# A change to a kernel

A Trainium2 kernel in raw Bass. Each change is traced through the code before it is run; then its result is given, and at the end why.

## The inputs

From the reference program:

~~~python
D_MODEL = 1024
BATCH = 1
SEQ = 256
DEPTH = 2
DEC_BATCH = 8
DEC_SEQ = 4
PAST_LEN = 2048
PAGE_SIZE = 128
RET_HEADS = 8
RET_DK = 64
RET_DV = 128
GLA_HEADS = 4
GLA_DK = 128
GLA_DV = 256
GLA_GATE_RANK = 16
GLA_GATE_NORM = 16.0
RWKV_HEADS = 16
RWKV_HD = 64
RWKV_W = RWKV_HEADS * RWKV_HD
RWKV_DECAY_RANK = 64
RWKV_A_RANK = 64
RWKV_GATE_RANK = 128
RWKV_GN_EPS = 64e-5
D_FF = 2816
N_EXPERTS = 8
TOP_K = 2
N_BRANCH = 3
CHUNK = 64
ROPE_BASE = 10000.0
EPS = 1e-6
RET_PROJ = 2 * RET_HEADS * RET_DK + 2 * RET_HEADS * RET_DV
GLA_PROJ = 2 * GLA_HEADS * GLA_DK + 2 * GLA_HEADS * GLA_DV + GLA_GATE_RANK
RWKV_PROJ = 3 * RWKV_W + RWKV_DECAY_RANK + RWKV_A_RANK + RWKV_GATE_RANK
MERGE_COLS = N_BRANCH * D_MODEL
IN_COLS = RET_PROJ + GLA_PROJ + RWKV_PROJ + MERGE_COLS
kernel_name = 'hybrid_retention_rwkv7_gla_decoder_step'
~~~

The reference program's inputs, by name, type and shape:

~~~text
x_prompt: float32 [1, 256, 1024]
x_sample: float32 [8, 4, 1024]
state_ret: float32 [2, 8, 8, 64, 128]
state_gla: float32 [2, 8, 4, 128, 256]
state_rwkv: float32 [2, 8, 16, 64, 64]
state_shift: float32 [2, 8, 3328]
norm_mix: float32 [2, 1024]
norm_ffn: float32 [2, 1024]
w_in: float32 [2, 1024, 12560]
gla_gk_up: float32 [2, 16, 512]
gla_gk_bias: float32 [2, 512]
gla_norm_w: float32 [2, 256]
rwkv_mu: float32 [2, 3328]
rwkv_w0: float32 [2, 1024]
rwkv_w_up: float32 [2, 64, 1024]
rwkv_a0: float32 [2, 1024]
rwkv_a_up: float32 [2, 64, 1024]
rwkv_g_up: float32 [2, 128, 1024]
rwkv_kk_scale: float32 [2, 1024]
rwkv_ka: float32 [2, 1024]
rwkv_rk: float32 [2, 16, 64]
rwkv_ln_w: float32 [2, 1024]
rwkv_ln_b: float32 [2, 1024]
w_branch: float32 [2, 3, 1024, 1024]
w_out: float32 [2, 1024, 1024]
ffn_w1: float32 [1, 1024, 2816]
ffn_w3: float32 [1, 1024, 2816]
ffn_w2: float32 [1, 2816, 1024]
moe_router: float32 [1, 1024, 8]
moe_w1: float32 [1, 8, 1024, 2816]
moe_w3: float32 [1, 8, 1024, 2816]
moe_w2: float32 [1, 8, 2816, 1024]
norm_final: float32 [1024]
~~~

## The kernel

This version passes the check below. Parts that the changes do not touch are left out, as marked.

~~~python
from contextlib import ExitStack, contextmanager
import numpy as np
import concourse.bass as bass
from concourse import mybir
F32 = mybir.dt.float32
U32 = mybir.dt.uint32
U8 = mybir.dt.uint8
ALU = mybir.AluOpType
ACT = mybir.ActivationFunctionType
D = 1024
DEPTH = 2
NP = 256
NB, NT = 8, 4
NS = NB * NT
T = NP + NS
TILE = 128
PAST = 2048
KT = D // 128
RET_H, RET_DK, RET_DV = 8, 64, 128
GLA_H, GLA_DK, GLA_DV, GLA_RANK = 4, 128, 256, 16
RW_H, RW_HD = 16, 64
RW_COLS = 3328
NLORA = 2
RW_SLABS = RW_COLS // 128
FF = 2816
FT = FF // 128
NE = 8
# ... lines 28 to 31 left out
EPS = 1e-6
GN_EPS = 64e-5
KAPPA = float(np.exp(-0.5))
RING = 8
SIDE_BEGUN = 6
WORK = 16032
# ... lines 38 to 51 left out
    return sum(g for g, n in STREAM[:p] if place < n)
UP_SLABS = 2 * FT
DOWN_SLABS = 24
HALF = T // 2
PAIRS_UP, PAIRS_DOWN = KT // 2, FT // 2
FF_SLABS = UP_SLABS + DOWN_SLABS
V_MIX, V_FFN, V_GKB, V_GNW, V_MU, V_W0, V_A0, V_KKS, V_KA, V_RK, V_LNW, V_LNB, NV = (
# ... lines 59 to 61 left out
GT = NS // 2
UP = NP + GT + CH
LEVELS64 = LEVELS[:-1]
def constants():
# ... lines 66 to 70 left out
    c["eps"] = np.tile(np.array([EPS, 1e-12, GN_EPS, 0.0]), (128, 1))
# ... lines 72 to 114 left out
    off, at = 0, {}
    for k, v in c.items():
        at[k] = (off, v.shape[1])
# ... lines 118 to 127 left out
    first, first_x, second = m[0][rows, :CH], m[0].T[rows, :CH], m[1][rows, :CH]
    m += [x[rows, :CH] for x in m[:len(LEVELS64)]] + [x.T[rows, :CH] for x in m[:len(LEVELS64)]]
    m += [first_x, first_x, first_x & sample, (first & sample)[:, :GT], (second & sample)[:, :GT]]
    row, tok = rows[:, None], np.arange(GT)[None, :]
# ... lines 132 to 147 left out
        sig = Signals(nc, name)
        with nc.Block() as block:
            yield block, sig
def rep(ap, axis, n):
    shape = list(ap.shape)
    return ap.unsqueeze(axis).to_broadcast(shape[:axis] + [n] + shape[axis:])
def wide(ap, n):
    return ap.to_broadcast(list(ap.shape[:-1]) + [n])
def build(nc, xT_in, w_mix, w_lora, w_rank, w_gkup, vec_in, vecf_in, router_in, w_ff, s_ret, s_gla, s_rw,
# ... lines 157 to 159 left out
    xT = sb("xT", [128, KT, T])
    hT = sb("hT", [128, KT, T])
    merged = sb("merged", [128, KT, T])
    proj = sb("proj", [128, 24, T])
    y_ret = sb("y_ret", [128, KT, T])
    y_gla = sb("y_gla", [128, KT, T])
    ring = sb("ring", [128, RING, KT, 128])
    lora_w = sb("lora_w", [128, KT, 272])
    gkup = sb("gkup", [16, 512])
    vec = sb("vec", [128, NV])
# ... lines 170 to 175 left out
    work = sb("work", [128, WORK])
    psum = nc.alloc_psum_tensor("psum", [128, 8 * 512], F32)
    bank = [psum[:, 512 * i:512 * i + 512] for i in range(8)]
# ... lines 179 to 181 left out
    ident, ones, headones, eye64 = cst("ident"), cst("ones"), cst("headones"), cst("eye64")
    headmean = cst("headmean")
    eps, tiny, gn_eps = (cst("eps")[:, i:i + 1] for i in range(3))
# ... lines 185 to 196 left out
    def settle(eng):
        eng.sem_inc(settled, 1)
    def grant(eng, *sems, by=1):
        for sem in sems:
            eng.sem_inc(sem, by)
    class Work:
        def __init__(self, region=None):
            self.at, self.region = 0, work[:, :] if region is None else region
        def __call__(self, *dims):
            n = int(np.prod(dims))
            assert self.at + n <= self.region.shape[1], (self.at, n)
            ap = self.region[:, self.at:self.at + n]
            self.at += n
            if len(dims) == 1:
                return ap
            names = [f"d{i}" for i in range(len(dims))]
            return ap.rearrange(f"p ({' '.join(names)}) -> p {' '.join(names)}", **dict(zip(names, dims)))
# ... lines 214 to 222 left out
    class Between:
# ... lines 224 to 235 left out
        def __call__(self, n, narrow=False):
            self.narrow = narrow
            for _ in range(n):
                next(self.products, None)
    settled = nc.alloc_semaphore(name="settled")
# ... lines 241 to 246 stand in the diff
            w = Work()
            self.cum, self.shin, self.shout = w(4, T), w(RW_SLABS, NB), w(RW_SLABS, 1 + NB)
            self.end = w.at
    slab_in = [nc.alloc_semaphore(name=f"slab_in{s}") for s in range(RING)]
    slab_done = nc.alloc_semaphore(name="slab_done")
    rank_in = [nc.alloc_semaphore(name=f"rank_in{s}") for s in range(2)]
    wr = lora_w[:, :, :].rearrange("p k n -> p (k n)")[:, 0:512].rearrange("p (s n) -> p s n", s=2)
    def rw_slab(n):
        if n in RW_ORDER[0]:
            return merged[:, 2 + RW_ORDER[0].index(n), :]
# ... lines 257 to 267 left out
    def load_first_group(sp, p, start=0):
        before = STREAM[p - 1][1] if p else 0
# ... lines 270 to 282 left out
    def load_ff_slab(sp, e, j, s, done, n=KT):
# ... lines 284 to 296 left out
    FIRST, MIDDLE, LAST_TWO = bank[0:6:3], bank[1:6:3], bank[2:6:3]
    def flat(ap):
        return ap.rearrange("p n t -> p (n t)")
    def sum_tiles(region, n, blocks):
        return (region[:, i, 0:128 * blocks].rearrange("p (k m) -> p k m", m=128) for i in range(n))
    def block_group(out, weights, x, ready=lambda k: None):
        for k in range(PAIRS_UP):
# ... lines 304 to 310 stand in the diff
        block_group(x[:, 2 * HALF:3 * HALF], a1[:, 0:4], h[:, 0:4, 0:HALF], lambda k: ready(k))
        block_group(x[:, 0:HALF], a1[:, 4:8], h[:, 4:8, 0:HALF], lambda k: ready(k + 4))
        pe.wait_ge(sig("wsum"), 4 * q + 3)
# ... lines 314 to 319 stand in the diff
        block_group(y[:, HALF:2 * HALF], s3, t3).then_inc(sig("middle_ps"), 1)
        pe.wait_ge(sig("wsum"), 4 * q + 4)
        block_group(z[:, 0:HALF], s4, h[:, 4:8, HALF:T])
        block_group(z[:, HALF:2 * HALF], a2[:, 4:8], t4).then_inc(slab_done, 2)
    def weight_sums(eng, op, sig, n, sums, blocks):
        (a11, a12), (a21, a22) = blocks
        s1, s2, s3, s4 = sums
        op.tensor_tensor(s1, a21, a22, ALU.add).then_inc(sig("wsum"), 1)
        op.tensor_tensor(s3, a11, a21, ALU.subtract).then_inc(sig("wsum"), 1)
        eng.wait_ge(sig("wsum"), 4 * n + 1)
        op.tensor_tensor(s2, s1, a11, ALU.subtract).then_inc(sig("wsum"), 1)
        eng.wait_ge(sig("wsum"), 4 * n + 3)
        op.tensor_tensor(s4, a12, s2, ALU.subtract).then_inc(sig("wsum"), 1)
    def activation_sums(dve, sig, n, out, lo, hi):
        t1, t2, t3, t4 = (out[:, i] for i in range(4))
        b11, b12, b21, b22 = lo[:, :, 0:HALF], lo[:, :, HALF:T], hi[:, :, 0:HALF], hi[:, :, HALF:T]
        nc.vector.tensor_tensor(t1, b12, b11, ALU.subtract).then_inc(sig("xsum"), 1)
        dve.wait_ge(sig("xsum"), n + 1)
        nc.vector.tensor_tensor(t2, b22, t1, ALU.subtract).then_inc(sig("xsum"), 1)
        nc.vector.tensor_tensor(t3, b22, b12, ALU.subtract).then_inc(sig("xsum"), 1)
        dve.wait_ge(sig("xsum"), n + 2)
        nc.vector.tensor_tensor(t4, b21, t2, ALU.subtract).then_inc(sig("xsum"), 1)
    def combine(dve, sig, q, done, c, first):
        two = lambda b: b[:, 0:2 * HALF].rearrange("p (n t) -> p n t", n=2)
        dve.wait_ge(sig("first"), q + 1)
        nc.vector.tensor_tensor(c[:, 0:5:4, :], two(FIRST[q % 2]), rep(first, 1, 2), ALU.add).then_inc(sig("u2"), 1)
        dve.wait_ge(sig("u2"), q + 1)
        dve.wait_ge(sig("middle_ps"), q + 1)
        nc.vector.tensor_tensor(c[:, 5:7, :], two(MIDDLE[q % 2]), rep(c[:, 4, :], 1, 2), ALU.add).then_inc(sig("u34"), 1)
        dve.wait_ge(sig("u34"), q + 1)
# ... lines 350 to 355 stand in the diff
        nc.scalar.activation(tail[:, :, 1:], ps[:, SAMPLE].rearrange("p (b t) -> p b t", t=NT), ACT.Copy)
        nc.scalar.activation(tail[:, :, 0:1], kept.shin[:, slab, :].unsqueeze(2), ACT.Copy)
        nc.scalar.activation(kept.shout[:, slab, 0:1], ps[:, NP - 1:NP], ACT.Copy)
        return nc.scalar.activation(kept.shout[:, slab, 1:1 + NB], ps[:, NP + NT - 1:T:NT], ACT.Copy)
    def mix_row(dve, sig, n, row, step, mu, out):
        nc.vector.tensor_tensor(step[:, 0:ROW - 1], row[:, 0:ROW - 1], row[:, 1:ROW],
                                ALU.subtract).then_inc(sig("step"), 1)
        dve.wait_ge(sig("step"), n + 1)
        nc.vector.scalar_tensor_tensor(out=out[:, 0:NP], in0=step[:, 0:NP], scalar=mu,
                                       in1=row[:, 1:1 + NP], op0=ALU.mult, op1=ALU.add)
        tail = slice(1 + NP, ROW)
        nc.vector.scalar_tensor_tensor(
# ... lines 368 to 370 left out
            op0=ALU.mult, op1=ALU.add).then_inc(sig("mixed"), 1)
# ... lines 372 to 374 left out
    def retention(nc, block, sig, layer, projected):
        w = Work()
        w.at = Kept().end
# ... lines 378 to 386 left out
        o, osq, lnv, rs = w(2, T), w(2, T), w(2, T), w(2, T)
# ... lines 388 to 393 left out
        PAIRS = RET_H // 2
        @block.sync
        def _(sp):
            def pair(i, load_next):
                sp.wait_ge(sig("stored"), i * 32 + 32)
                sp.dma_start(st, s_ret[layer, i]).then_inc(sig("state"), 16)
                sp.wait_ge(sig("fin"), i + 1)
                sp.dma_start(ret_p[layer, i], fin).then_inc(sig("stored"), 16)
                sp.wait_ge(sig("stS"), i * 2 + 2)
                sp.dma_start(ret_s[layer, i], st).then_inc(sig("stored"), 16)
                load_next()
# ... lines 405 to 408 left out
            sp.wait_ge(sig("stored"), PAIRS * 32 + 32)
        @block.tensor
        def _(pe):
            pe.wait_ge(projected("evacuated"), 4)
            pe.wait_ge(projected("taken"), 11)
# ... lines 414 to 490 left out
        def _(act):
            grant(act, sig("evac"), by=2)
            with act.Fori(0, PAIRS) as i:
                def evacuate(j):
                    act.wait_ge(slab_done, i * 6 + (slabs_before(layer, S_GLA) + j + 1))
                    settle(act)
                    nc.scalar.activation(proj[:, slabs_of_head(i)[j], :], B[6 + j % 2][:, 0:T],
                                         ACT.Silu if j >= 4 else ACT.Copy,
                                         scale=1.0 if j else GLA_DK ** -0.5).then_inc(sig("evac"), 1)
# ... lines 500 to 523 left out
                nc.scalar.activation(rs, lnv, ACT.Exp, scale=-0.5).then_inc(sig("rs"), 1)
# ... lines 525 to 528 left out
        def _(dve):
            grant(dve, sig("y"))
            with dve.Fori(0, PAIRS) as i:
# ... lines 532 to 568 left out
                dve.wait_ge(sig("rs"), i + 1)
                nc.vector.tensor_tensor(c1, o, rs, ALU.mult).then_inc(sig("on"), 1)
# ... lines 571 to 574 left out
    def gated_linear(nc, block, sig, layer, retained):
        w = Work()
        kept = Kept()
        w.at, cum = kept.end, kept.cum
# ... lines 579 to 586 left out
        o, osq, lnv, rs = w(2, T), w(2, T), w(T), w(T)
        row, step = w(2, ROW), w(2, ROW)
# ... lines 589 to 605 left out
        def _(sp):
# ... lines 607 to 628 left out
            sp.wait_ge(sig("row"), RW_SLABS)
            sp.dma_start(shift_out[layer], kept.shout).then_inc(sig("stored"), 16)
            sp.wait_ge(sig("stored"), GLA_H * 32 + 16)
        @block.tensor
        def _(pe):
            mm, transpose = nc.tensor.matmul, nc.tensor.transpose
            rw = Between([(lambda n=n: (pe.wait_ge(sig("row"), n + 1), slab_arrived(pe, S_RW, n // 6, n % 6)),
# ... lines 636 to 725 left out
            pe.wait_ge(sig("row"), GLA_H * 6 + 1)
# ... lines 727 to 729 left out
        def _(act):
            ac, cp = nc.scalar.activation, ACT.Copy
            def factors(i, L):
# ... lines 733 to 736 left out
                ac(f[:, :, 1, :], d[:, :, 1, :], ACT.Exp).then_inc(sig("fac"), 1)
# ... lines 738 to 800 left out
        def _(dve):
            tt, stt, pred = nc.vector.tensor_tensor, nc.vector.scalar_tensor_tensor, nc.vector.copy_predicated
# ... lines 803 to 915 left out
    def rwkv(nc, block, sig, layer):
# ... lines 917 to 938 left out
        o, oc, osq, lnv, rs = w(T), w(T), w(T), w(T), w(T)
# ... lines 940 to 965 left out
        def window(g, first=0):
# ... lines 967 to 1280 left out
        def _(act):
            cp = ACT.Copy
            def ac(out, in_, func, **kw):
                return nc.scalar.activation(out, in_, func, **kw)
            def sigmoids(i):
# ... lines 1286 to 1291 left out
                ac(a, LORA_A[:, 0:T], ACT.Sigmoid, bias=vec[:, V_A0 + i:V_A0 + i + 1]).then_inc(sig("sw"), 1)
# ... lines 1293 to 1300 left out
            def key_scale(i):
                nc.scalar.preload_act_table_set("natural_log_exp_and_others")
                act.wait_ge(sig("kk_ps"), i + 1)
                ac(lnk, P1[:, 0:T], ACT.Ln, bias=tiny).then_inc(sig("lnk"), 1)
                act.wait_ge(sig("lnk"), i + 1)
                ac(rsk, lnk, ACT.Exp, scale=-0.5).then_inc(sig("rsk"), 1)
            def decays(i):
# ... lines 1308 to 1310 left out
                ac(e_ex, dex, ACT.Exp, scale=-KAPPA).then_inc(sig("e"), 1)
                ac(eend, dend, ACT.Exp, scale=-KAPPA).then_inc(sig("eend"), 1)
# ... lines 1313 to 1316 left out
                ac(d[:, 4:], cum[:, NP + NT - 1:T:NT], ACT.Exp, scale=-KAPPA).then_inc(sig("ec"), 1)
# ... lines 1318 to 1338 left out
            def squares(i):
                act.wait_ge(sig("oc"), i + 1)
                ac(osq, oc, ACT.Square).then_inc(sig("osq"), 1)
            def rstd(i):
                act.wait_ge(sig("var_ps"), i + 1)
                ac(lnv, E[:, 0:T], ACT.Ln, bias=gn_eps).then_inc(sig("lnv"), 1)
                act.wait_ge(sig("lnv"), i + 1)
                ac(rs, lnv, ACT.Exp, scale=-0.5).then_inc(sig("rs"), 1)
# ... lines 1347 to 1382 left out
        def _(dve):
            tt, stt, ts = nc.vector.tensor_tensor, nc.vector.scalar_tensor_tensor, nc.vector.tensor_scalar
# ... lines 1385 to 1432 left out
            def decayed_states(i):
# ... lines 1434 to 1439 left out
                tt(dgm, rep(eye64, 1, 3), wide(edec[i % 2][:, 1:4].unsqueeze(2), CH), ALU.mult).then_inc(sig("dgm"), 1)
# ... lines 1441 to 1445 left out
            def clear_inverse(i):
                copy(X, rep(eye64, 1, 6))
                copy(XT, rep(eye64, 1, 6)).then_inc(sig("eye"), 1)
            def start_inverse(i):
                dve.wait_ge(sig("X_init_ps"), i + 1)
                dve.wait_ge(sig("eye"), i + 1)
                pred(by_head(X), rep(first_mask, 2, 2), SCORES2[:, :, 0:3 * CH].rearrange("p h (c s) -> p c h s", c=3)).then_inc(sig("X"), 1)
                pred(Po, rep(sample_mask[3], 1, 2), SCORES2[:, :, 3 * CH + GT:3 * CH + 2 * GT]).then_inc(sig("Po"), 1)
# ... lines 1454 to 1456 left out
                pred(Po, rep(sample_mask[4], 1, 2), SCORES2[:, :, 3 * CH + 3 * GT:4 * CH]).then_inc(sig("Ps"), 1)
                dve.wait_ge(sig("A_ps"), i + 1)
                pred(by_head(XT[:, 0:4]), rep(rep(mask64(1), 1, 2), 1, 2), score_units(0, 0)).then_inc(sig("XT"), 1)
            def mask_scores(i):
                tt(by_head(bPb[:, :, 1]), score_units(0, 1), rep(rep(cst("causal64"), 1, 2), 1, 2), ALU.mult)
                tt(PkPr.rearrange("p (c h) m s -> p c h (m s)", h=2),
                   SCORES[:, :, 2 * 128:4 * 128].rearrange("p h (c x) -> p c h x", c=2),
                   rep(rep(cst("strict_causal64"), 1, 2), 1, 2), ALU.mult).then_inc(sig("Pk"), 1)
            def level(i, n):
# ... lines 1466 to 1470 left out
                pred(XT[:, 0:4], rep(mask64(LEVELS64[n + 1]), 1, 4), u(W[:, NP:2 * NP], 4)).then_inc(sig("X"), 1)
# ... lines 1472 to 1475 left out
            def side_gate(i):
                dve.wait_ge(slab_done, i * 4 + (slabs_before(layer, S_SIDE) + 3))
                tt(merged[:, i, :], SIDE_BANK[0][:, 0:T], gate[:, 0, :], ALU.mult).then_inc(sig("side_used"), 1)
# ... lines 1479 to 1502 left out
            def final_state(i):
# ... lines 1504 to 1507 left out
                dve.sem_inc(sig("S"), 1)
# ... lines 1509 to 1515 left out
            def norm(i):
                dve.wait_ge(sig("rs"), i + 1)
# ... lines 1518 to 1528 left out
            copy(Po, rep(eye64[:, GT:2 * GT], 1, 2)).then_inc(sig("padded"), 1)
# ... lines 1530 to 1591 left out
    def mix_out(nc, block, sig, layer, delta):
        w = Work()
        gate, part, sq = w(4, T), w(2, T), w(2, T)
        lnv, rs = w(T), w(T)
        act1, hid = w(2, T), w(FT, T)
        wsum = w(2, 4, PAIRS_UP * 128)
        def down_sums(n):
            return wsum[:, n // 2 % 2].rearrange("p i m -> p (i m)")[:, 1024 * (n % 2):1024 * (n % 2) + 1024].rearrange(
                "p (i m) -> p i m", i=4)
        spare = Work(y_gla[:, :, :].rearrange("p k t -> p (k t)"))
        quad, first_product = spare(2, 7, HALF), spare(2, HALF)
        xsum_up = Work(y_ret[:, :, :].rearrange("p k t -> p (k t)"))(4, PAIRS_UP, HALF)
        xsum_down = Work(proj[:, :, :].rearrange("p k t -> p (k t)"))(4, PAIRS_DOWN, HALF)
        SUM, OUT, LG = bank[7], bank[4:7], bank[0]
        dense = layer == 0
        FF0 = slabs_before(layer, len(STREAM))
        @block.sync
        def _(sp):
            load_group(sp, S_RW_OUT, 1)
            load_first_group(sp, S_OUT)
# ... lines 1612 to 1623 stand in the diff
        @block.tensor
        def _(pe):
            def logits(k):
                if k == 0:
                    pe.wait_ge(sig("router"), 1)
                pe.wait_ge(sig("mixed"), k + 1)
                last = nc.tensor.matmul(LG[0:NE, 0:T], router[:, k, :], xT[:, k, :], start=(k == 0), stop=(k == KT - 1))
# ... lines 1631 to 1645 left out
            for s in range(RING):
                slab_arrived(pe, S_OUT, 0, s)
                if s >= 3:
                    pe.wait_ge(sig("mixed"), s - 2)
                for k in range(KT):
                    if s == 0:
                        pe.wait_ge(sig("merged"), k + 1)
# ... lines 1653 to 1657 left out
            pe.wait_ge(sig("summed"), KT - 1)
# ... lines 1659 to 1662 left out
            nc.tensor.matmul(SUM[:, 0:T], ones, sq[:, 1, :], start=False, stop=True).then_inc(sig("sum"), 1)
# ... lines 1664 to 1666 left out
            if dense:
                for f in range(FT):
                    for n in (2 * f, 2 * f + 1):
                        arrived(pe, n % RING, n // RING)
                    if f >= 2:
                        pe.wait_ge(sig("taken"), f - 1)
                    seven_products(pe, sig, f, ring[:, 2 * f % RING], ring[:, (2 * f + 1) % RING],
                                   sum_tiles(wsum[:, f % 2], 4, 4), xsum_up, hT,
                                   lambda k: f == 0 and pe.wait_ge(sig("normed"), k + 1))
                for n in range(DOWN_SLABS):
# ... lines 1677 to 1683 left out
                    if begin:
                        pe.wait_ge(sig("taken"), q - 1)
                    if n < 6:
                        pe.wait_ge(sig("product"), pairs[-1] + PAIRS_DOWN + 1)
                        pe.wait_ge(sig("xsum"), 4 * n + 8)
                    for k, p in enumerate(pairs):
# ... lines 1690 to 1692 left out
                        in_halves(x[:, 2 * HALF:3 * HALF], blocks[:, 0, k], lo[:, 0:HALF], opens, False)
                        in_halves(x[:, 0:HALF], blocks[:, 1, k], hi[:, 0:HALF], False, False)
                        if k == 0:
                            pe.wait_ge(sig("wsum"), 4 * (FT + n) + 3)
                        last = in_halves(x[:, HALF:2 * HALF], s2[:, k], t2, False, closes)
                        if closes:
                            last.then_inc(sig("first_ps"), 1)
                        in_halves(y[:, 0:HALF], s1[:, k], t1, opens, False)
                        last = in_halves(y[:, HALF:2 * HALF], s3[:, k], t3, False, closes)
                        if closes:
                            last.then_inc(sig("middle_ps"), 1)
                        if k == 0:
                            pe.wait_ge(sig("wsum"), 4 * (FT + n) + 4)
# ... lines 1706 to 1711 stand in the diff
            def square(n):
                act.wait_ge(sig("mixed"), n + 1)
                if n % KT >= 2:
                    act.wait_ge(sig("summed"), n - 1 - n // KT)
                ac(sq[:, n % 2, :], xT[:, n % KT, :], ACT.Square).then_inc(sig("square"), 1)
            for m in range(KT):
# ... lines 1718 to 1721 left out
                ps = bank[6 + n] if n < OUT_EARLY else bank[n % 4]
# ... lines 1723 to 1726 left out
            act.wait_ge(sig("sum"), 1)
            ac(lnv, SUM[:, 0:T], ACT.Ln, scale=1.0 / D, bias=eps).then_inc(sig("lnv"), 1)
            act.wait_ge(sig("lnv"), 1)
            ac(rs, lnv, ACT.Exp, scale=-0.5).then_inc(sig("rs"), 1)
            if dense:
                for q in range(FT + KT // 2):
# ... lines 1733 to 1735 left out
                    ac(first_product[:, q % 2, :], FIRST[q % 2][:, 2 * HALF:3 * HALF], ACT.Copy).then_inc(sig("first"), 1)
                    if q < FT:
                        act.wait_ge(sig("outer"), q + 1)
                        if q >= 2:
                            act.wait_ge(sig("product"), q - 1)
                        ac(act1[:, q % 2, :], quad[:, q % 2, 0:2, :].rearrange("p n t -> p (n t)"),
                           ACT.Silu).then_inc(sig("silu"), 1)
# ... lines 1743 to 1748 stand in the diff
            def add_slab(n, src):
                tt(xT[:, n % KT, :], xT[:, n % KT, :], src, ALU.add).then_inc(sig("mixed"), 1)
            def add_square(n):
                dve.wait_ge(sig("square"), n + 1)
                if n % KT == 0:
                    nc.vector.tensor_copy(sqacc, sq[:, n % 2, :]).then_inc(sig("summed"), 1)
                else:
                    dve.wait_ge(sig("summed"), n - n // KT)
                    tt(sqacc, sqacc, sq[:, n % 2, :], ALU.add).then_inc(sig("summed"), 1)
            if not dense:
                tt(router[:, :, :], router[:, :, :], wide(vec[:, V_FFN:V_FFN + KT].unsqueeze(2), NE),
                   ALU.mult).then_inc(sig("router"), 1)
            for m in range(KT):
# ... lines 1762 to 1764 left out
                tt(part[:, m % 2, :], bank[n % 4][:, 0:T], gate[:, m % 4, :], ALU.mult).then_inc(sig("part"), 1)
                dve.wait_ge(sig("part"), m + 1)
                tt(merged[:, m, :], merged[:, m, :], part[:, m % 2, :], ALU.add).then_inc(sig("merged"), 1)
# ... lines 1768 to 1772 left out
            def up_weight_sums(f):
# ... lines 1774 to 1777 left out
                a1, a2 = ring[:, 2 * f % RING], ring[:, (2 * f + 1) % RING]
                weight_sums(dve, nc.vector, sig, f, sum_tiles(wsum[:, f % 2], 4, 4),
                            ((a1[:, 0:4], a1[:, 4:8]), (a2[:, 0:4], a2[:, 4:8])))
            def down_weight_sums(n):
                j = UP_SLABS + n
                arrived(dve, j % RING, j // RING)
                dve.wait_ge(slab_done, FF0 + UP_SLABS + (n - 3 if n >= 4 else n // 2 * 2 - 2))
                c = len(down_pairs(j))
                b = ring[:, j % RING, 0:4 * c, :].rearrange("p (b k) m -> p b k m", b=4)
                weight_sums(dve, nc.vector, sig, FT + n, sum_tiles(down_sums(n), 4, c), ((b[:, 0], b[:, 1]), (b[:, 2], b[:, 3])))
            def add_pair(q):
                c = quad[:, (FT + q) % 2]
                combine(dve, sig, FT + q, FF0 + UP_SLABS + 6 * q + 6, c, first_product[:, (FT + q) % 2, :])
# ... lines 1791 to 1796 stand in the diff
            if dense:
                up_weight_sums(0)
                dve.wait_ge(sig("rs"), 1)
                for k in range(KT):
                    stt(out=hT[:, k, :], in0=xT[:, k, :], scalar=vec[:, V_FFN + k:V_FFN + k + 1], in1=rs, op0=ALU.mult,
                        op1=ALU.mult).then_inc(sig("normed"), 1)
                dve.wait_ge(sig("normed"), KT)
                activation_sums(dve, sig, 0, xsum_up, hT[:, 0:4, :], hT[:, 4:8, :])
                for f in range(FT):
                    if f + 1 < FT:
# ... lines 1807 to 1812 left out
                    dve.wait_ge(sig("taken"), f + 1)
# ... lines 1814 to 1816 left out
                    if done > 0 and (done % 2 == 0 or f == FT - 1):
                        n = (done - 1) // 2
                        pairs = down_pairs(UP_SLABS + n)
                        dve.wait_ge(sig("product"), f + 1)
                        activation_sums(dve, sig, 4 * n + 4, xsum_down[:, :, pairs[0]:pairs[-1] + 1, :],
                                        hid[:, pairs[0]:pairs[-1] + 1, :],
                                        hid[:, pairs[0] + PAIRS_DOWN:pairs[-1] + PAIRS_DOWN + 1, :])
                for n in range(2, DOWN_SLABS):
                    down_weight_sums(n)
                    if n % 6 == 2 and n > 6:
                        add_pair(n // 6 - 1)
                    if n % 6 == 4 and n > 6:
# ... lines 1829 to 1834 stand in the diff
        w.at = 10 * T
        htok, htok2 = w(2, D), w(2, 128)
        slot, base, gate2, weight = w(2, 3), w(2, 3), w(2, 3), w(3)
        lgn = w(T)
        lg, best, pick8 = w(3, NE), w(3, NE), w(3, NE).bitcast(U32)
# ... lines 1840 to 1842 left out
        total, npass, more, end, first = w(NE), w(NE), w(NE), w(NE), w(NE)
        before, ctlf = w(MAXP, NE), w(MAXP + 1)
# ... lines 1845 to 1849 left out
        lnv = w(T)
# ... lines 1851 to 1854 left out
        LG, LT, RANK = bank[0], bank[1], bank[0][:, 0:4 * NE]
        HG, SC, DOWN, SUM = bank[4:8], bank[1], bank[2:4], bank[0]
# ... lines 1857 to 1869 left out
        def _(sp):
# ... lines 1871 to 1876 left out
            def load_down(p, e, d):
                if d >= DRING:
                    sp.wait_ge(slab_done, count(p, FF_SLABS, FF0 + UP_SLABS + d - DRING + 1))
# ... lines 1880 to 1882 left out
                sp.dma_start(down_ring[:, d % DRING, 0:n], w_ff[e, UP_SLABS + d, :, 0:n]).then_inc(down_in[d % DRING], 16)
# ... lines 1884 to 1908 left out
            for k in range(0, KT, 2):
                sp.wait_ge(sig("normed"), k + 2)
                sp.dma_start(yT_out[:, k:k + 2, :], hT[:, k:k + 2, :]).then_inc(sig("stored"), 16)
# ... lines 1912 to 1918 left out
        def _(pe):
# ... lines 1920 to 1944 left out
            def ranks():
# ... lines 1946 to 1952 left out
                mm(RANK[:, 3 * NE:4 * NE], ones[0:NS], member[0:NS, 4, :], start=False, stop=True).then_inc(sig("rank"), 1)
# ... lines 1954 to 1971 left out
            def up(p, n, turn):
# ... lines 1973 to 1977 left out
                pe.wait_ge(sig("w3_free" if n % 2 else "w1_free"), turn * (RING // 2) + count(p, FT, n // 2 + 1))
# ... lines 1979 to 1981 left out
            def scatter_matrix(p):
                pe.wait_ge(sig("gated"), count(p, 1, 1))
                pe.wait_ge(sig("w3_free"), count(p, FT, FT + 1))
# ... lines 1985 to 2011 left out
            def expert(p):
# ... lines 2013 to 2023 left out
                pe.wait_ge(sig("w3_free"), count(p, FT, FT + 2))
# ... lines 2025 to 2032 left out
            def square_sum(k):
                pe.wait_ge(sig("square"), k + 1)
                last = mm(SUM[:, 0:T], ones, sq[:, k % 4, :], start=(k == 0), stop=(k == KT - 1))
                last.then_inc(sig("summed"), 1)
# ... lines 2037 to 2062 left out
        def _(act):
            ac, cp = nc.scalar.activation, ACT.Copy
            def silu(p, f):
# ... lines 2066 to 2068 left out
                act.wait_ge(sig("w3_free"), count(p, FT, f + 1))
                ac(act1[:, f % 2, :], bank[2 * f % 4][:, 0:CAP], ACT.Silu).then_inc(sig("w1_free"), 1)
            def take_down(p, m):
                act.wait_ge(slab_done, count(p, FF_SLABS, FF0 + UP_SLABS + 3 * m + 3))
# ... lines 2073 to 2092 left out
            def square(k):
                if k >= 4:
                    act.wait_ge(sig("summed"), k - 3)
                ac(sq[:, k % 4, :], xT[:, k, :], ACT.Square).then_inc(sig("square"), 1)
            grant(act, sig("w1_free"), sig("oT"), sig("otok"), by=2)
            for i in range(2):
# ... lines 2099 to 2101 left out
                if i == 0:
                    act.wait_ge(sig("dif"), 1)
                    ac(ex, ex, ACT.Exp).then_inc(sig("exp"), 1)
            act.wait_ge(sig("htok_ps"), 3)
            ac(htok2, bank[6][:, 0:256].rearrange("p (j n) -> p j n", j=2), cp).then_inc(sig("htok"), 1)
# ... lines 2107 to 2118 left out
            act.wait_ge(sig("summed"), KT)
            ac(lnv, SUM[:, 0:T], ACT.Ln, scale=1.0 / D, bias=eps).then_inc(sig("lnv"), 1)
            act.wait_ge(sig("lnv"), 1)
            ac(lgn, lnv, ACT.Exp, scale=-0.5).then_inc(sig("rs"), 1)
        @block.vector
        def _(dve):
            tt, ts, stt = nc.vector.tensor_tensor, nc.vector.tensor_scalar, nc.vector.scalar_tensor_tensor
# ... lines 2126 to 2131 left out
            def flat(x):
                return x.rearrange("p c i -> p (c i)")
# ... lines 2134 to 2138 left out
            dve.wait_ge(merge("rs"), 1)
            tt(lgn[0:NE], LG[0:NE, 0:T], rs[0:NE], ALU.mult).then_inc(sig("lgn"), 1)
# ... lines 2141 to 2189 left out
            then(nc.vector.tensor_tensor_scan(end, cst("ones")[:, 0:NE], npass, 0.0, ALU.mult, ALU.add))
# ... lines 2191 to 2205 left out
            def choose(p, f):
                if f == 2:
                    equal().then_inc(sig("pick"), 1)
                elif f == 3:
                    dve.wait_ge(sig("pick"), count(p, 5, 1))
                    tt(pick.rearrange("p c i n -> p (c i) n"), pick.rearrange("p c i n -> p (c i) n"),
                       column_of(flat(gate2), CAP), ALU.mult).then_inc(sig("pick"), 1)
# ... lines 2213 to 2228 left out
            def add_up(p, m):
                dve.wait_ge(sig("sc_ps"), count(p, KT, m + 1))
                k = (m - 2) % KT
                tt(xT[:, k, :], xT[:, k, :], ADD[m % 2][:, 0:T], ALU.add).then_inc(sig("added"), 1)
            def expert(p):
                for f in range(FT):
# ... lines 2235 to 2237 left out
                    dve.wait_ge(sig("w1_free"), count(p, FT, f + 3))
# ... lines 2239 to 2250 left out
            for m in range(2):
                dve.wait_ge(sig("sc_ps"), LAST + (m + 1))
                settle(dve)
                tt(xT[:, KT - 2 + m, :], xT[:, KT - 2 + m, :], ADD[m][:, 0:T], ALU.add).then_inc(sig("added"), 1)
            dve.wait_ge(sig("rs"), 1)
            for k in range(KT):
                stt(out=hT[:, k, :], in0=xT[:, k, :], scalar=vecf[:, k:k + 1], in1=lgn, op0=ALU.mult,
                    op1=ALU.mult).then_inc(sig("normed"), 1)
    def project_in(nc, block, sig, layer):
# ... lines 2260 to 2266 stand in the diff
        sq = w(2, T)
        w.at = 8090
# ... lines 2269 to 2277 stand in the diff
            for n in (2 * p, 2 * p + 1):
                slab_arrived(eng, S_RET, n // RING, n % RING)
        @block.sync
        def _(sp):
            if first:
                sp.dma_start(table[:, 0:FRONT], table_in[:, 0:FRONT]).then_inc(sig("front"), 16)
                for k in range(0, KT, 2):
                    sp.dma_start(xT[:, k:k + 2, :], xT_in[:, k:k + 2, :]).then_inc(sig(f"x{k}"), 16)
                sp.dma_start(vec[:, :], vec_in[0]).then_inc(sig("vec"), 16)
                sp.dma_start(lora_w[:, :, :], w_lora[0]).then_inc(sig("lora_w"), 16)
                sp.dma_start(gkup[:, :], w_gkup[0]).then_inc(sig("gkup"), 16)
                load_first_group(sp, S_RET)
                sp.dma_start(table[:, FRONT:], table_in[:, FRONT:]).then_inc(sig("table"), 16)
            sp.dma_start(kept.shin, s_shift[layer]).then_inc(sig("shift"), 16)
            if first:
# ... lines 2293 to 2297 left out
            load_first_group(sp, S_GLA)
            if first:
                sp.wait_ge(sig("small"), 32)
        @block.tensor
        def _(pe):
# ... lines 2303 to 2337 stand in the diff
            def take_first(p):
                act.wait_ge(sig("first_ps"), p + 1)
                if p >= 2:
                    act.wait_ge(sig("u2"), p - 1)
                ac(first_product[:, p % 2, :], FIRST[p % 2][:, 2 * HALF:3 * HALF], cp).then_inc(sig("first"), 1)
            def evacuate(p, func=cp):
                act.wait_ge(sig("taken"), p + 1)
                ac(flat(proj[:, 2 * p:2 * p + 2, :]), flat(quad[:, p % 2, 0:4, :]), func).then_inc(sig("evacuated"), 1)
            nc.scalar.preload_act_table_set("natural_log_exp_and_others")
            if first:
                for k in range(KT):
                    act.wait_ge(sig(f"x{k // 2 * 2}"), 16)
# ... lines 2350 to 2378 stand in the diff
            ac(lora[0:64, 0, :], lora[0:64, 0, :], ACT.Tanh)
            ac(lora[:, 1, :], lora[:, 1, :], ACT.Sigmoid)
            for p in range(2 * RING // 2, PAIRS):
                evacuate(p, ACT.Silu)
                if p + 1 < PAIRS:
                    take_first(p + 1)
            nc.scalar.preload_act_table_set("natural_log_exp_and_others")
        @block.vector
        def _(dve):
            tt, stt, ts = nc.vector.tensor_tensor, nc.vector.scalar_tensor_tensor, nc.vector.tensor_scalar
            def mix(s):
                dve.wait_ge(sig("row"), s + 1)
                mix_row(dve, sig, s, row[:, s], step[:, s], vec[:, V_MU + 24 + s:V_MU + 25 + s], lora[:, s, :])
            def pair_sums(p):
                pair_arrived(dve, p)
                if p >= 2:
                    dve.wait_ge(slab_done, slabs_before(layer, S_RET) + 2 * p - 2)
                a1, a2 = ring[:, 2 * p % RING], ring[:, (2 * p + 1) % RING]
                weight_sums(dve, nc.vector, sig, p, sum_tiles(wsum[:, p % 2], 4, 4),
                            ((a1[:, 0:4], a1[:, 4:8]), (a2[:, 0:4], a2[:, 4:8])))
            def pair(p):
                if p >= 2:
                    dve.wait_ge(sig("evacuated"), p - 1)
                combine(dve, sig, p, slabs_before(layer, S_RET) + 2 * p + 2, quad[:, p % 2], first_product[:, p % 2, :])
            nc.vector.memset(row[:, :, 0:1], 0.0).then_inc(sig("zero_col"), 1)
            if first:
                for k in range(KT):
# ... lines 2406 to 2443 stand in the diff
            for h in range(GLA_H):
                nc.vector.tensor_tensor_scan(kept.cum[:, h, :], cst("keep"), la[:, h, :], 0.0, ALU.mult, ALU.add)
# ... lines 2446 to 2452 stand in the diff
    for layer in range(DEPTH):
        with phase(nc, f"in{layer}") as (block, projected):
            project_in(nc, block, projected, layer)
            retained = Signals(nc, f"ret{layer}")
            retention(nc, block, retained, layer, projected)
            gated_linear(nc, block, Signals(nc, f"gla{layer}"), layer, retained)
        with phase(nc, f"rw{layer}") as (block, delta):
            rwkv(nc, block, delta, layer)
            merge = Signals(nc, f"mix{layer}")
            rs = mix_out(nc, block, merge, layer, delta)
            if layer > 0:
                experts(nc, block, Signals(nc, "moe"), layer, merge, rs)
def kernel(**inputs):
# ... lines 2466 to 2478 left out
    w_lora = np.empty((DEPTH, 128, KT, 272), np.float32)
    w_rank = np.empty((DEPTH, KT, 128, 256), np.float32)
    for l in range(DEPTH):
# ... lines 2482 to 2493 left out
        low = np.concatenate([parts[2][:, 3072:], w[:, o1 + 3072:o2]], 1)
        w_lora[l] = low.reshape(KT, 128, 272).transpose(1, 0, 2)
# ... lines 2496 to 2515 left out
    vec = np.concatenate([feat(a[k]) for k in ("norm_mix", "norm_ffn", "gla_gk_bias", "gla_norm_w")]
# ... lines 2517 to 2555 left out
~~~

## The check

Each version is built for the chip and then run in the instruction-level simulator with its race detector on. The run must end, and the outputs must be finite and agree with the reference within bounds. A version can fail by a data race, a semaphore race, a deadlock, NaN or inf, wrong values, a read of memory that it has not written, or a refusal by the build. The simulator fills memory that was never written with NaN and refuses most reads of bytes that still belong to an earlier tile.

## Change 1, to the kernel above

~~~diff
--- before.py
+++ after.py
@@ -241,6 +241,9 @@
     SAMPLE = slice(NP, T)
     masks32 = work[:, 12400:12400 + MASKS.shape[1]].bitcast(U32)
     sqacc = work[:, WORK - T:WORK]
+    unscaled, in_scale = merged, work[:, WORK - 2 * T:WORK - T]
+    xsum_in = Work(y_ret[:, :, :].rearrange("p k t -> p (k t)"))(4, PAIRS_UP, HALF)
+    GK_PS, LORA_PS, SUM_PS = bank[6], bank[1:3], bank[7]
     ROW = 1 + NP + (NT + 1) * NB
     class Kept:
         def __init__(self):
@@ -304,7 +307,7 @@
             ready(k)
             last = in_halves(out, weights[:, k], x[:, k], start=(k == 0), stop=(k == PAIRS_UP - 1))
         return last
-    def seven_products(pe, sig, q, a1, a2, sums, xsums, h, ready=lambda k: None):
+    def seven_products(pe, sig, q, a1, a2, sums, xsums, h, ready=lambda k: None, middle_free=lambda: None):
         s1, s2, s3, s4 = sums
         t1, t2, t3, t4 = (xsums[:, i] for i in range(4))
         x, y, z = FIRST[q % 2], MIDDLE[q % 2], LAST_TWO[q % 2]
@@ -314,6 +317,7 @@
         if q == 0:
             pe.wait_ge(sig("xsum"), 2)
         block_group(x[:, HALF:2 * HALF], s2, t2).then_inc(sig("first_ps"), 1)
+        middle_free()
         block_group(y[:, 0:HALF], s1, t1)
         if q == 0:
             pe.wait_ge(sig("xsum"), 4)
@@ -350,6 +354,31 @@
         dve.wait_ge(slab_done, done)
         nc.vector.tensor_tensor(c[:, 1:3, :], two(LAST_TWO[q % 2]), c[:, 5:7, :], ALU.add).then_inc(sig("outer"), 1)
         nc.vector.tensor_tensor(c[:, 3, :], MIDDLE[q % 2][:, 0:HALF], c[:, 6, :], ALU.add).then_inc(sig("taken"), 1)
+    def low_rank_products(pe, sig, squares, after):
+        for k in range(KT):
+            pe.wait_ge(sig("unscaled"), k + 1)
+            ends = dict(start=(k == 0), stop=(k == KT - 1))
+            nc.tensor.matmul(GK_PS[0:GLA_RANK, 0:T], lora_w[:, k, 256:272], unscaled[:, k, :], **ends)
+            for s in range(NLORA):
+                last = nc.tensor.matmul(LORA_PS[s][:, 0:T], lora_w[:, k, 128 * s:128 * s + 128], unscaled[:, k, :], **ends)
+            if k == KT - 1:
+                last.then_inc(sig("low_ps"), 1)
+            if k == after:
+                pe.wait_ge(sig(squares[0]), squares[1])
+                nc.tensor.matmul(SUM_PS[:, 0:T], ones, sqacc, start=True, stop=True).then_inc(sig("in_sum"), 1)
+    def input_scale(act, sig, lnv):
+        act.wait_ge(sig("in_sum"), 1)
+        nc.scalar.activation(lnv, SUM_PS[:, 0:T], ACT.Ln, scale=1.0 / D, bias=eps).then_inc(sig("in_lnv"), 1)
+        act.wait_ge(sig("in_lnv"), 1)
+        nc.scalar.activation(in_scale, lnv, ACT.Exp, scale=-0.5).then_inc(sig("in_rs"), 1)
+    def weigh(k):
+        return nc.vector.tensor_scalar(unscaled[:, k, :], xT[:, k, :], vec[:, V_MIX + k:V_MIX + k + 1], None, ALU.mult)
+    def scale_input(dve, sig, sums_before):
+        dve.wait_ge(sig("in_rs"), 1)
+        dve.wait_ge(sig("unscaled"), KT)
+        nc.vector.tensor_tensor(hT[:, :, :], unscaled[:, :, :], rep(in_scale, 1, KT), ALU.mult).then_inc(sig("scaled"), 1)
+        dve.wait_ge(sig("scaled"), 1)
+        activation_sums(dve, sig, sums_before, xsum_in, hT[:, 0:4, :], hT[:, 4:8, :])
     def fill_row(row, kept, slab, r, ps):
         tail = row[:, r, 1 + NP:ROW].rearrange("p (b t) -> p b t", t=NT + 1)
         nc.scalar.activation(row[:, r, 1:1 + NP], ps[:, 0:NP], ACT.Copy)
@@ -1612,12 +1641,13 @@
             if dense:
                 for j in range(FF_SLABS):
                     load_ff_slab(sp, 0, j, j % RING, FF0 + j - RING + 1, dense_slab_width(j))
-                sp.wait_ge(sig("normed"), KT)
-                sp.dma_start(vec[:, :], vec_in[layer + 1]).then_inc(sig("next"), 16)
-                sp.dma_start(lora_w[:, :, :], w_lora[layer + 1]).then_inc(sig("next"), 16)
-                sp.dma_start(gkup[:, :], w_gkup[layer + 1]).then_inc(sig("next"), 16)
+                    if j == UP_SLABS:
+                        sp.wait_ge(sig("normed"), KT)
+                        sp.dma_start(vec[:, :], vec_in[layer + 1]).then_inc(sig("next_vec"), 16)
+                        sp.dma_start(lora_w[:, :, :], w_lora[layer + 1]).then_inc(sig("next_low"), 16)
+                        sp.dma_start(gkup[:, :], w_gkup[layer + 1]).then_inc(sig("next_up"), 16)
                 load_next_layer(sp)
-                sp.wait_ge(sig("next"), 3 * 16)
+                sp.wait_ge(sig("next_up"), 16)
             else:
                 for j in range(RING):
                     load_ff_slab(sp, 1, j, j, FF0 + j - RING + 1)
@@ -1706,6 +1736,9 @@
                         in_halves(z[:, 0:HALF], s4[:, k], hi[:, HALF:T], opens, False)
                         last = in_halves(z[:, HALF:2 * HALF], blocks[:, 3, k], t4, False, closes)
                     last.then_inc(slab_done, 1)
+                pe.wait_ge(sig("taken"), FT + 3)
+                pe.wait_ge(sig("next_low"), 16)
+                low_rank_products(pe, sig, ("summed", 2 * KT), KT - 2)
         @block.scalar
         def _(act):
             ac = nc.scalar.activation
@@ -1743,6 +1776,7 @@
                     else:
                         for m in range(2 * (q - FT), 2 * (q - FT) + 2):
                             square(KT + m)
+                input_scale(act, sig, lnv)
         @block.vector
         def _(dve):
             tt, stt = nc.vector.tensor_tensor, nc.vector.scalar_tensor_tensor
@@ -1791,6 +1825,11 @@
                 dve.wait_ge(sig("taken"), FT + q + 1)
                 for r in range(2):
                     add_slab(KT + 2 * q + r, flat(c[:, 2 * r:2 * r + 2, :]))
+                if q == 0:
+                    dve.wait_ge(sig("next_vec"), 16)
+                for k in range(2 * q, 2 * q + 2):
+                    dve.wait_ge(sig("mixed"), KT + k + 1)
+                    weigh(k).then_inc(sig("unscaled"), 1)
             def add_squares(q):
                 for m in range(2 * q, 2 * q + 2):
                     add_square(KT + m)
@@ -1829,6 +1868,7 @@
                         add_squares(n // 6 - 1)
                 add_pair(KT // 2 - 1)
                 add_squares(KT // 2 - 1)
+                scale_input(dve, sig, 4 * (1 + (PAIRS_DOWN + 1) // 2))
         return rs
     def experts(nc, block, sig, layer, merge, rs):
         w = Work()
@@ -2260,7 +2300,7 @@
         kept = Kept()
         w = Work()
         w.at = kept.end
-        lnv, rs = w(T), w(T)
+        lnv = w(T)
         z, neg, la = w(4, T), w(4, T), w(4, T)
         gk = w(T)
         row, step = w(2, ROW), w(2, ROW)
@@ -2269,9 +2309,9 @@
         wsum = w(2, 4, PAIRS_UP * 128)
         spare = Work(flat(y_gla[:, :, :]))
         quad, first_product = spare(2, 7, HALF), spare(2, HALF)
-        xsum = Work(flat(y_ret[:, :, :]))(4, PAIRS_UP, HALF)
-        SUM, GK, LORA = bank[7], bank[4], bank[5:7]
-        Z = bank[4:8]
+        w.at = 14480
+        low = w(NLORA, T)
+        Z = bank[6], bank[7], bank[6], bank[7]
         first = layer == 0
         PAIRS = 3 * RING // 2
         def pair_arrived(eng, p):
@@ -2303,35 +2343,28 @@
             mm = nc.tensor.matmul
             if first:
                 pe.wait_ge(sig("front"), 16)
-            pe.wait_ge(sig("squares"), KT)
-            mm(SUM[:, 0:T], ones, sqacc, start=True, stop=True).then_inc(sig("sum"), 1)
-            if first:
                 pe.wait_ge(sig("lora_w"), 16)
-            for k in range(KT):
-                pe.wait_ge(sig("normed"), k + 1)
-                last = mm(GK[0:GLA_RANK, 0:T], lora_w[:, k, 256:272], hT[:, k, :], start=(k == 0), stop=(k == KT - 1))
-            last.then_inc(sig("gk_ps"), 1)
-            for s in range(NLORA):
-                for k in range(KT):
-                    last = mm(LORA[s][:, 0:T], lora_w[:, k, 128 * s:128 * s + 128], hT[:, k, :],
-                              start=(k == 0), stop=(k == KT - 1))
-                last.then_inc(sig("lora_ps"), 1)
+                low_rank_products(pe, sig, ("added_square", KT), 0)
+            def z_products(hs):
+                for h in hs:
+                    last = mm(Z[h][:, 0:T], gkup[:, 128 * h:128 * h + 128], gk[0:GLA_RANK, :], start=True, stop=True)
+                last.then_inc(sig("z_ps"), 1)
             for p in range(PAIRS):
                 pair_arrived(pe, p)
-                if p == 1:
-                    pe.wait_ge(sig("z"), 1)
                 if p >= 2:
                     pe.wait_ge(sig("taken"), p - 1)
                 seven_products(pe, sig, p, ring[:, 2 * p % RING], ring[:, (2 * p + 1) % RING],
-                               sum_tiles(wsum[:, p % 2], 4, 4), xsum, hT)
+                               sum_tiles(wsum[:, p % 2], 4, 4), xsum_in, hT,
+                               lambda k: p == 0 and first and pe.wait_ge(sig("scaled"), 1),
+                               lambda: p == 0 and pe.wait_ge(sig("low"), NLORA))
                 if p == 0:
                     pe.wait_ge(sig("gk"), 1)
-                    pe.wait_ge(sig("row"), NLORA)
                     if first:
                         pe.wait_ge(sig("gkup"), 16)
-                    for h in range(GLA_H):
-                        last = mm(Z[h][:, 0:T], gkup[:, 128 * h:128 * h + 128], gk[0:GLA_RANK, :], start=True, stop=True)
-                    last.then_inc(sig("z_ps"), 1)
+                    z_products((0, 1))
+                if p == 1:
+                    pe.wait_ge(sig("z"), 1)
+                    z_products((2, 3))
         @block.scalar
         def _(act):
             ac, cp = nc.scalar.activation, ACT.Copy
@@ -2350,29 +2383,31 @@
                     if k >= 2:
                         act.wait_ge(sig("added_square"), k - 1)
                     ac(sq[:, k % 2, :], xT[:, k, :], ACT.Square).then_inc(sig("square"), 1)
-            act.wait_ge(sig("sum"), 1)
-            ac(lnv, SUM[:, 0:T], ACT.Ln, scale=1.0 / D, bias=eps).then_inc(sig("lnv"), 1)
-            act.wait_ge(sig("lnv"), 1)
-            ac(rs, lnv, ACT.Exp, scale=-0.5).then_inc(sig("rs"), 1)
-            act.wait_ge(sig("gk_ps"), 1)
-            ac(gk[0:GLA_RANK], GK[0:GLA_RANK, 0:T], cp).then_inc(sig("gk"), 1)
+                input_scale(act, sig, lnv)
             act.wait_ge(sig("shift"), 16)
             act.wait_ge(sig("zero_col"), 1)
             for s in range(NLORA):
-                act.wait_ge(sig("lora_ps"), s + 1)
-                fill_row(row, kept, 24 + s, s, LORA[s]).then_inc(sig("row"), 1)
+                act.wait_ge(sig("low"), s + 1)
+                fill_row(row, kept, 24 + s, s, low[:, s, :]).then_inc(sig("row"), 1)
+            def take_z(n):
+                act.wait_ge(sig("z_ps"), n + 1)
+                for h in range(2 * n, 2 * n + 2):
+                    last = ac(z[:, h, :], Z[h][:, 0:T], ACT.Identity, bias=vec[:, V_GKB + h:V_GKB + h + 1])
+                last.then_inc(sig("z"), 1)
             take_first(0)
-            act.wait_ge(sig("z_ps"), 1)
-            for h in range(GLA_H):
-                last = ac(z[:, h, :], Z[h][:, 0:T], ACT.Identity, bias=vec[:, V_GKB + h:V_GKB + h + 1])
-            last.then_inc(sig("z"), 1)
+            take_z(0)
             evacuate(0)
             take_first(1)
+            take_z(1)
+            evacuate(1)
+            take_first(2)
             act.wait_ge(sig("neg"), 1)
             ac(neg, neg, ACT.Exp).then_inc(sig("ez"), 1)
+            evacuate(2)
+            take_first(3)
             act.wait_ge(sig("ez"), 1)
             ac(neg, neg, ACT.Ln, bias=1.0).then_inc(sig("lnz"), 1)
-            for p in range(1, 2 * RING // 2):
+            for p in range(3, 2 * RING // 2):
                 evacuate(p)
                 take_first(p + 1)
             act.wait_ge(sig("mixed"), NLORA)
@@ -2406,38 +2441,40 @@
                     dve.wait_ge(sig("square"), k + 1)
                     if k == 0:
                         nc.vector.tensor_copy(sqacc, sq[:, 0, :]).then_inc(sig("added_square"), 1)
+                        dve.wait_ge(sig("vec"), 16)
                     else:
                         dve.wait_ge(sig("added_square"), k)
                         tt(sqacc, sqacc, sq[:, k % 2, :], ALU.add).then_inc(sig("added_square"), 1)
-                    dve.wait_ge(sig("added_square"), k + 1)
-                    dve.sem_inc(sig("squares"), 1)
-                dve.wait_ge(sig("vec"), 16)
+                    dve.wait_ge(sig(f"x{k // 2 * 2}"), 16)
+                    weigh(k).then_inc(sig("unscaled"), 1)
+                scale_input(dve, sig, 0)
             else:
-                dve.sem_inc(sig("squares"), KT)
-            dve.wait_ge(sig("rs"), 1)
-            for k in range(KT):
-                stt(out=hT[:, k, :], in0=xT[:, k, :], scalar=vec[:, V_MIX + k:V_MIX + k + 1], in1=rs, op0=ALU.mult,
-                    op1=ALU.mult).then_inc(sig("normed"), 1)
-            dve.wait_ge(sig("normed"), KT)
-            activation_sums(dve, sig, 0, xsum, hT[:, 0:4, :], hT[:, 4:8, :])
+                dve.sem_inc(sig("xsum"), 4)
             pair_sums(0)
+            if first:
+                dve.wait_ge(sig("low_ps"), 1)
+            tt(gk[0:GLA_RANK], GK_PS[0:GLA_RANK, 0:T], in_scale[0:GLA_RANK], ALU.mult).then_inc(sig("gk"), 1)
+            for s in range(NLORA):
+                tt(low[:, s, :], LORA_PS[s][:, 0:T], in_scale, ALU.mult).then_inc(sig("low"), 1)
             for s in range(NLORA):
                 mix(s)
             pair_sums(1)
             pair(0)
             pair_sums(2)
-            dve.wait_ge(sig("z"), 1)
+            pair(1)
+            pair_sums(3)
+            dve.wait_ge(sig("z"), 2)
             stt(out=neg, in0=z, scalar=-1.0, in1=z, op0=ALU.mult, op1=ALU.min).then_inc(sig("neg"), 1)
             ts(la, z, 0.0, None, ALU.min).then_inc(sig("minz"), 1)
-            pair(1)
-            pair_sums(3)
+            pair(2)
+            pair_sums(4)
             dve.wait_ge(sig("minz"), 1)
             dve.wait_ge(sig("lnz"), 1)
             tt(la, la, neg, ALU.subtract).then_inc(sig("ls"), 1)
             dve.wait_ge(sig("ls"), 1)
             ts(la, la, 1.0 / 16.0, None, ALU.mult).then_inc(sig("la"), 1)
-            pair(2)
-            pair_sums(4)
+            pair(3)
+            pair_sums(5)
             dve.wait_ge(sig("la"), 1)
             if first:
                 dve.wait_ge(sig("table"), 16)
@@ -2446,7 +2483,7 @@
             if first:
                 dve.wait_ge(sig("masks"), 16)
                 nc.vector.tensor_copy(masks[:, :], masks32)
-            for p in range(3, PAIRS):
+            for p in range(4, PAIRS):
                 pair(p)
                 if p + 2 < PAIRS:
                     pair_sums(p + 2)
~~~

### Trace

**1. The diff, hunk by hunk.**
- Globals: `unscaled` aliases `merged`. `in_scale` is work[15456:15744], `xsum_in` lies over y_ret, and the PSUM names are GK_PS bank 6, LORA_PS banks 1 and 2, SUM_PS bank 7.
- `seven_products`: new callback `middle_free` before the first write of MIDDLE.
- New helpers `low_rank_products`, `input_scale`, `weigh`, `scale_input`; semaphores `unscaled`, `low_ps`, `in_sum`, `in_lnv`, `in_rs`, `scaled`.
- mix_out sync: the next layer's vec, lora_w and gkup load at j == UP_SLABS; `next` splits into `next_vec`, `next_low`, `next_up`.
- mix_out tensor, dense: waits on `taken` and `next_low`, then `low_rank_products(pe, sig, ("summed", 2 * KT), KT - 2)`.
- mix_out scalar, dense: `input_scale`. mix_out vector: `weigh` in `add_pair`, `scale_input` at the end.
- project_in buffers: `rs` removed, `low` at 14480, Z becomes banks 6, 7, 6, 7.
- project_in tensor, scalar and vector: low-rank work only when `first`; z in two rounds; the pair order shifts by one.

**2. Work space.** T = 288. In mix_out, gate, part and sq end at 2304, lnv and rs at 2880, act1 at 3456, hid (22·288) at 9792, wsum (4096) at 13888. `in_scale` starts at 15456 and sqacc at 15744, so neither is hit. In project_in wsum covers 8090 to 12186 and `low` 14480 to 15056, below `in_scale`. The width of MASKS from 12400 is in left-out lines, so its distance from `low` cannot be formed.

**3. PSUM banks at the end of mix_out.** Do banks 1 and 2 still hold products? FIRST is banks 0 and 3, MIDDLE 1 and 4, LAST_TWO 2 and 5. The down groups are q = 22, 23, 24, 25; q = 24 uses banks 0, 1, 2. `pe.wait_ge(sig("taken"), FT + 3)` asks for 25, which is q = 24 taken. `outer`, which reads LAST_TWO, precedes `taken` on the same strict-FIFO VectorE queue. Group 25 sits in banks 3 to 5, so there is no clash.

**4. PSUM banks in project_in.** For p = 0, `middle_free` waits `low` >= 2 before bank 1 is written; bank 2 follows later. `z_products((0, 1))` follows the wait on `gk`, after which bank 6 has been read; the gk multiply needs in_scale, which follows ACT's read of bank 7. The second z round waits `z` >= 1, so banks 6 and 7 are free again.

**5. Early loads.** Is vec overwritten while still needed? `sp.wait_ge(sig("normed"), KT)` is kept. The last printed dense use of vec is V_FFN in the `normed` loop. At j = 44 the slab load already asks for slab_done near FF0 + 37, which lies past `normed`, so the moved wait holds nothing back. DVE waits `next_vec` 16 before `weigh`, PE waits `next_low` 16, and SP waits `next_up`.

**6. `xsum` count.** `scale_input` receives 4·(1 + 12//2) = 28. The up sums give 4. The down sums use bases 4n + 4 for n = 0 to 5, so they end at 28. The count agrees.

**7. The wait on `summed`.** In `low_rank_products`, with `after` = 6:
`if k == after: pe.wait_ge(sig(squares[0]), squares[1])`, that is, `summed` >= 16. How many increments are there?

Each `add_square(n)` gives one. The second round is `add_squares(q)` for q = 0 to 3, so n = 8 to 15: 8 increments. The calls for the first round are in left-out lines, but the printed lines fix their number:
- PE waits `pe.wait_ge(sig("summed"), KT - 1)`, 7, and then ends the sum with `matmul(SUM[:, 0:T], ones, sq[:, 1, :], start=False, stop=True)`. sq slot 1 holds n = 7, so the last square goes through PE directly and not into sqacc. An eighth add would count it twice or race PE's read.
- `dve.wait_ge(sig("summed"), n - n // KT)`: n = 1 waits 1 and n = 7 would wait 7. In round two n = 9 waits 8, which must mean that the copy at n = 8 is done. That holds only if round one left 7.
- ACT's `act.wait_ge(sig("summed"), n - 1 - n // KT)`: n = 10 waits 8, meaning that slot 0 of n = 8 has been read. Again round one left 7.

So `summed` is 7 after round one, 8 after n = 8, 9 after n = 9, and 15 after n = 15. The maximum is 15, and PE waits for 16.

**8. Following it.** Could something later raise it? After `add_squares(KT // 2 - 1)` DVE enters `scale_input`, which waits `in_rs` >= 1. ACT's `input_scale` waits `in_sum` >= 1 before producing it. `in_sum` comes only from PE's SUM matmul, which stands behind the wait for 16. PE, ACT and DVE therefore stand still, with `summed` at 15. No printed line in layer 0 adds another increment after n = 15, and `sig` is per phase.

**9. The same helper in project_in.** Is ("added_square", KT) short too? There the copy at k = 0 and the adds for k = 1 to 7 each increment, giving 8 = KT. PE waits at k = 0 for all eight, and DVE's loop needs nothing from PE, so it moves on. The contrast is that this path adds all eight squares into sqacc.

**10. Rest of project_in.** ACT order is take_first(0), take_z(0), evacuate(0), take_first(1), take_z(1), evacuate(1), take_first(2), then the wait on `neg`. DVE's pair(2) needs `first` 3 and `evacuated` 1, both issued before that wait. PE at p = 1 needs wsum from pair_sums(1), which precedes pair(0). No cycle. For layer 1 `xsum` is raised by 4 and `low_ps` is skipped, which matches the wait counts.

**11. Weighing.** The banks, loads and project_in order close. The fault is the `summed` target of 16 against 15 increments, met on every schedule at the end of layer 0's feed-forward. What remains open on this fault is only the unprinted first-round calls, whose number three printed waits fix at 7. The forecast is a deadlock.

Verdict before the run: it deadlocks (chance of passing: 4 in 100).

### Result

The version deadlocked.

~~~text
DeadlockException: Deadlock detected!
simulate(): machine quiescent with 24 timeline(s) still parked — deadlock:
  The program has branches, so an instruction said to be still to come may never run.
  Core 0: PE is stuck at I-11392 (Matmult, kernel.py:368): mix0_summed (Sem202) is 15 and must be >= 16. Everything found on this core that adds to it has run; DVE I-12487 (TensorTensor, kernel.py:1791) is the last in program order.
  Core 0: PL is stuck at I-12511 (EventSemaphore, just before kernel.py:147): barrier_Pool_Activation_PE_DVE_SP_gather (Sem96) is 1 and must be >= 4. SP I-12521 (Drain, just before kernel.py:2331) would add 1,
~~~

## Trying a fix

Step 7 already found this fault: `mix0_summed` stands at 15, seven increments from the first norm and eight from the second, while the PE `Matmult` needs 16. The DVE instruction named is the last adder. The repair must ask for 15; `added_square` really reaches `KT`, so that call stays.

~~~diff
--- before.py
+++ after.py
@@ -1739,5 +1739,5 @@
                 pe.wait_ge(sig("taken"), FT + 3)
                 pe.wait_ge(sig("next_low"), 16)
-                low_rank_products(pe, sig, ("summed", 2 * KT), KT - 2)
+                low_rank_products(pe, sig, ("summed", 2 * KT - 1), KT - 2)
         @block.scalar
         def _(act):
~~~

The fifteenth increment is the add of square 15, so at 15 `sqacc` holds all eight squares of the second norm and nothing writes it again before the product reads it. `in_sum`, `in_lnv`, `in_rs` and `scaled` can then follow. The wait is exact, so no race is added. The risk is what the deadlock hid: the hand-over to layer 1 and the new z order there. Chance of passing: 85 in 100.

The patched version passed the check.

The run confirms that `2 * KT - 1` ends the wait and that nothing hidden behind the deadlock fails the check; the patched version was not run on a chip. The patch cures the fault and gives up nothing of the change: the wait still covers the add of square 15. The hand-over to layer 1 and the new z order passed together with it, and no run tested either alone. The count of seven rests partly on left-out calls, as in step 7.

## Why change 1 failed

The rule, from the code and the message, is that a `>=` wait above the highest value its semaphore reaches never ends. Before the change layer 1 took this sum in `project_in`, where PE waited for `squares` and DVE raised that semaphore by `KT` itself, so no printed wait asked for the final total of `mix0_summed`. A chip would hang too (not run): the Trainium skill's page on debugging hangs lists unsatisfiable semaphore waits as a cause.

The trace in hindsight. The forecast was right. Step 7 decided it and step 8 followed the stall through `in_sum` and `in_rs`. Two remarks say too much, though the verdict does not rest on them. Step 1 has the low-rank work run only when `first`, but the multiplies that read GK_PS and LORA_PS, and `z_products`, run in both layers. Step 8 calls `sig` per phase, but `mix_out` has a Signals object of its own, `mix0` in the message. Step 7 inferred the first round's count from three printed waits, and the message's total agrees with it. Step 2 left open the width of MASKS, and steps 5 and 10 rested partly on left-out lines; the patched version passing the check speaks for them in the simulator only.

To carry over. When a change makes a new consumer wait on an existing counter, count the increments actually issued, including any round whose last item bypasses the accumulator, instead of taking items times rounds.
